# Start-up rework: new channel-to-partition mapping in the input transpose, full-height weight loads, and finer cuts of the first two chunks

A Trainium2 kernel in Tile, reviewed for correctness before it was run.

## The reference

~~~python
import numpy as np
def setup_inputs():
    B, S, D = (16, 2048, 1024)
    return {'x': np.random.randn(B, S, D).astype(np.float32), 'w': np.random.randn(D, D).astype(np.float32), 'decay': (0.9 * np.random.rand(D) + 0.05).astype(np.float32)}
def reference(x, w, decay):
    B, S, D = x.shape
    xw = x @ w
    out = np.zeros_like(xw)
    out[:, 0, :] = xw[:, 0, :].copy()
    for t in range(1, S):
        out[:, t, :] = decay[None, :] * out[:, t - 1, :] + xw[:, t, :]
    return out.astype(np.float32)
import numpy as _np_drawn
_drawn = setup_inputs
def setup_inputs():
    _np_drawn.random.seed(47498954)
    return _drawn()
~~~

## The kernel before

This version passed the check below.

~~~python
import dataclasses
from contextlib import ExitStack
import concourse.bass as bass
import concourse.tile as tile
from concourse import mybir
from concourse._compat import with_exitstack
from concourse.masks import make_identity
FP32 = mybir.dt.float32
BF16 = mybir.dt.bfloat16
ALU = mybir.AluOpType
def _ap(ap_obj: bass.AP, new_ap, extra_offset=0):
    return dataclasses.replace(
        ap_obj,
        ap=[list(p) for p in new_ap],
        offset=ap_obj.offset + extra_offset,
    )
@with_exitstack
def kernel_body(
    ctx: ExitStack,
    tc: tile.TileContext,
    x: bass.AP,
    w: bass.AP,
    decay: bass.AP,
    out: bass.AP,
):
    nc = tc.nc
    pin = tc.keep_in_program_order
    B, S, D = x.shape
    assert w.shape == (D, D)
    NQ = 4
    P = 32
    CQ = D // NQ
    K = CQ // P
    M = K // 2
    TL = 512
    NJ = TL // P
    NC = S // TL
    R = K // 2
    CH = D // 2
    CR = CH // NQ
    const = ctx.enter_context(tc.tile_pool(name="const", bufs=1))
    sb = ctx.enter_context(tc.tile_pool(name="sb", bufs=1))
    psp = ctx.enter_context(tc.tile_pool(name="psp", bufs=1, space=bass.MemoryType.PSUM))
    turns = {}
    def ring(pool, name, count, shape, dtype=FP32):
        i = turns[name] = turns.get(name, -1) + 1
        return pool.tile(shape, dtype, name=f"{name}{i % count}")
    def quad(q):
        return slice(q * P, (q + 1) * P)
    chunks = [(b, c * TL) for b in range(B) for c in range(NC)]
    nch = len(chunks)
    groups = [[c, c + 1] for c in range(0, nch, 2)]
    for g in groups:
        assert chunks[g[0]][0] == chunks[g[1]][0]
    dec = const.tile([128, K], FP32, name="dec")
    squares = [const.tile([128, K], FP32, name="squares")]
    wsb = const.tile([128, K, K, NQ, P], BF16, name="wsb")
    wcols = wsb.rearrange("p k (h r) q i -> p k h q r i", h=2)
    def ot_tile(nj):
        return ring(sb, "ot", 4, [128, nj, CR])
    xb_of = {}
    xw_of = {}
    xt_of = {}
    def load(c, q, j0=0, j1=NJ):
        b, t0 = chunks[c]
        if c not in xb_of:
            xb_of[c] = ring(sb, "xb", 3, [128, NJ, CQ], BF16)
        pin(nc.gpsimd.dma_start(
            out=xb_of[c][quad(q), j0:j1],
            in_=_ap(x, [[D, P], [P * D, j1 - j0], [1, CQ]],
                    (b * S + t0 + j0 * P) * D + q * CQ)))
    def turn(c, j0=0, j1=NJ, m0=0, m1=M):
        if c not in xw_of:
            xw_of[c] = ring(sb, "xw", 2, [128, M, NJ, P, 2], BF16)
        src = xb_of[c][:, j0:j1].rearrange("p j c -> p (j c)").bitcast(FP32)
        dst = xw_of[c].rearrange("p m j i e -> p (m j i e)").bitcast(FP32)
        pin(nc.vector.transpose(
            out=dst.rearrange("p (m j i) -> p j m i", m=M, i=P)[:, j0:j1, m0:m1],
            in_=src.rearrange("p (j m c) -> p j m c", m=M, c=P)[:, :, m0:m1]))
    def part(c, copy, m0, m1, j0=0, j1=NJ):
        if c not in xt_of:
            xt_of[c] = ring(sb, "xt", 5, [128, M, 2, TL], BF16)
        src = xw_of[c][:, m0:m1, j0:j1].rearrange("p m j i e -> p m e (j i)")
        pin(copy(out=xt_of[c][:, m0:m1, :, j0 * P:j1 * P], in_=src))
    def matmul(ps, n, k, xt, t0=0, t1=TL, start=0, pairs=None):
        if pairs is None:
            rhs = xt[:, k // 2, k % 2, t0:t1]
        else:
            rhs = pairs[:, k // 2, t0 // P:t1 // P, :, k % 2].rearrange("p j i -> p (j i)")
        lhs = wsb[:, k, n].rearrange("p q i -> p (q i)")
        return pin(nc.tensor.matmul(
            out=ps[:, t0 % ps.shape[1]:][:, 0:t1 - t0],
            lhsT=lhs,
            rhs=rhs,
            start=(k == 0 and t0 == start),
            stop=(k == K - 1),
        ))
    last = {}
    class Tile:
        def __init__(self, g, n, ps, outlets):
            self.b, self.t0 = chunks[g[0]]
            self.T = TL * len(g)
            self.n, self.ps, self.outlets = n, ps, outlets
            self.paired = n % R != R - 1
            if len(tiles) in flips or len(tiles) - len(slots) in flips:
                self.paired = not self.paired
            self.turn = len(tiles)
            self.lot = sum(t.paired for t in tiles)
            self.prev = None if self.t0 == 0 else last[n]
            if self.t0 + self.T < S:
                last[n] = const.tile([128, 1], FP32, name=f"keep{n}", bufs=2)
                self.keep = last[n]
            else:
                self.keep = None
        @property
        def so(self):
            if not hasattr(self, "held"):
                self.held = sb.tile([128, 2 * TL + 2], FP32, name=f"so{self.turn % 4}")
            return self.held
        def decayed(self, *srcs):
            h = ring(sb, "h", 4, [128, TL])[:, 0:self.T // 2]
            size = self.T // 2 // len(srcs)
            for i, src in enumerate(srcs):
                pin(nc.scalar.activation(
                    out=h[:, i * size:(i + 1) * size], in_=src,
                    func=mybir.ActivationFunctionType.Copy,
                    scale=dec[:, self.n:self.n + 1]))
            return h
        def parts(self):
            return self.ps if isinstance(self.ps, tuple) else (self.ps,)
        def pair(self):
            if self.paired:
                self.copy()
                self.odd()
                self.zero()
                self.join()
        def copy(self):
            self.xs = sb.tile([128, 2 * TL], FP32, name=f"xs{self.lot % 3}")[:, 0:self.T]
            size = self.T // len(self.parts())
            for i, ps in enumerate(self.parts()):
                pin(nc.scalar.copy(out=self.xs[:, i * size:(i + 1) * size], in_=ps))
        def odd(self):
            size = self.T // len(self.parts())
            self.g = self.decayed(*[ps[:, 0:size:2] for ps in self.parts()])
        def zero(self):
            if self.prev is None:
                pin(nc.gpsimd.memset(self.so[:, 1:2], 0.0))
            else:
                pin(nc.scalar.copy(out=self.so[:, 1:2], in_=self.prev))
        def join(self):
            odds = self.xs[:, 1:self.T:2]
            pin(nc.gpsimd.tensor_tensor(out=odds, in0=self.g, in1=odds, op=ALU.add))
        def scan(self):
            T, n, so = self.T, self.n, self.so
            if self.paired:
                pin(nc.vector.tensor_tensor_scan(
                    out=so[:, 3:T + 2:2],
                    data0=squares[-1][:, n:n + 1].to_broadcast([128, T // 2]),
                    data1=self.xs[:, 1:T:2],
                    initial=0.0 if self.prev is None else self.prev,
                    op0=ALU.mult,
                    op1=ALU.add,
                ))
            else:
                size = T // len(self.parts())
                for i, ps in enumerate(self.parts()):
                    self.run(ps, i * size, size)
        def run(self, ps, t, size):
            n, so = self.n, self.so
            if t:
                before = so[:, t + 1:t + 2]
            else:
                before = 0.0 if self.prev is None else self.prev
            return pin(nc.vector.tensor_tensor_scan(
                out=so[:, t + 2:t + 2 + size],
                data0=dec[:, n:n + 1].to_broadcast([128, size]),
                data1=ps,
                initial=before,
                op0=ALU.mult,
                op1=ALU.add,
            ))
        def scan_half(self, half):
            size = self.T // 2
            self.run(self.ps[half], half * size, size)
        def complete(self):
            if self.paired:
                self.even()
                self.fill()
            if self.keep is not None:
                self.save()
        def even(self):
            self.h = self.decayed(self.so[:, 1:self.T + 1:2])
        def late(self, half):
            size = self.T // 2
            t = half * size
            h = ring(sb, "h", 4, [128, TL])[:, 0:size // 2]
            pin(nc.scalar.activation(
                out=h, in_=self.so[:, t + 1:t + size + 1:2],
                func=mybir.ActivationFunctionType.Copy,
                scale=dec[:, self.n:self.n + 1]))
            pin(nc.gpsimd.tensor_tensor(
                out=self.so[:, t + 2:t + size + 2:2], in0=h,
                in1=self.xs[:, t:t + size:2], op=ALU.add))
        def fill(self):
            T = self.T
            pin(nc.gpsimd.tensor_tensor(
                out=self.so[:, 2:T + 2:2], in0=self.h, in1=self.xs[:, 0:T:2], op=ALU.add))
        def save(self):
            pin(nc.scalar.copy(out=self.keep, in_=self.so[:, self.T + 1:self.T + 2]))
        def back(self, half=None):
            n, c0 = self.n, self.n % R * P
            for outlet in self.outlets:
                if half not in (None, outlet.half):
                    continue
                t0, nj = outlet.t0, outlet.nj
                pin(nc.vector.transpose(
                    out=outlet.ot[:, :, c0:c0 + P],
                    in_=self.so[:, 2 + t0:2 + t0 + nj * P].rearrange(
                        "p (i t) -> p i t", t=P)))
                outlet.missing.remove(n)
                if not outlet.missing:
                    outlet.store(self.b, self.t0)
    class Outlet:
        def __init__(self, ns, nj, half=0, queues=(nc.sync,), pieces=1):
            self.pieces = pieces
            self.ns, self.missing, self.half = ns, set(ns), half
            self.nj, self.t0, self.queues = nj, half * nj * P, queues
            self.ot = ot_tile(nj)
        def store(self, b, t0):
            n0 = self.ns[0]
            c0 = n0 % R * P
            size = len(self.ns) * P
            nj = self.nj // self.pieces
            for j in range(0, self.nj, nj):
                for i, q in enumerate((0, 2, 1, 3)):
                    pin(self.queues[i % len(self.queues)].dma_start(
                        out=_ap(out, [[D, P], [P * D, nj], [1, size]],
                                (b * S + t0 + self.t0 + j * P) * D
                                + n0 // R * CH + q * CR + c0),
                        in_=self.ot[quad(q), j:j + nj, c0:c0 + size]))
    room = [ot_tile(2 * NJ).rearrange("p j c -> p (j c)") for _ in range(2)]
    size = M * CH
    stage = {(0, 0): room[0][:, 0:size],
             (0, 1): room[0][:, size:size * 3 // 2].bitcast(BF16),
             (1, 0): room[1][:, 0:size // 2].bitcast(BF16),
             (1, 1): room[1][:, size // 2:size].bitcast(BF16)}
    def load_w(queues, h, e):
        for i, q in enumerate((0, 2, 1, 3)):
            pin(queues[i % len(queues)].dma_start(
                out=stage[h, e][quad(q)].rearrange("p (m d) -> p m d", m=M),
                in_=_ap(w, [[2 * D, P], [2 * P * D, M], [1, CH]],
                        (q * CQ + e) * D + h * CH)))
    def settle(h, e, m, copy, r0=0, r1=R):
        src = stage[h, e][:, m * CH:(m + 1) * CH]
        pin(copy(out=wcols[:, 2 * m + e, h][:, :, r0:r1],
                 in_=src.rearrange("p (q r i) -> p q r i", q=NQ, r=R)[:, :, r0:r1]))
    wide = const.tile([128, TL], FP32, name="wide")
    idle = wide[:, 0:TL // 2].bitcast(BF16)
    spare = ring(psp, "spare", 1, [128, TL])
    rows = const.tile([128, 2, P], FP32, name="rows")
    seed = const.tile([128, 128], FP32, name="seed")
    load_w((nc.sync, nc.scalar), 0, 0)
    pin(nc.vector.memset(wide, 0.0))
    pin(nc.vector.memset(seed, 0.0))
    pin(nc.scalar.copy(out=seed[:, 0:1], in_=wide[:, 0:1]))
    gate = const.tile([128, 128], BF16, name="gate")
    pin(nc.vector.memset(gate, 0.0))
    def spin(count, by, on):
        for _ in range(count):
            pin(nc.tensor.matmul(out=spare, lhsT=by, rhs=on, start=True, stop=True))
    spin(5, seed, wide)
    H = NJ // 2
    cuts = (((0, H + 2), (H + 2, NJ)), ((0, H), (H, NJ)))
    cols = const.tile([128, 2, P], FP32, name="cols")
    def load_half(i):
        for q in range(NQ):
            load(i // 2, q, *cuts[i // 2][i % 2])
    def spin_on(q):
        pin(nc.scalar.copy(out=gate[quad(q), 0:1], in_=xb_of[0][quad(q), 0, 0:1]))
        spin(1, gate, idle)
    def load_part(i):
        load_w((nc.gpsimd,), *((0, 1), (1, 0), (1, 1))[i])
    def part_one(i, copy):
        part(i // 8, copy, i % 4, i % 4 + 1, *cuts[i // 8][i // 4 % 2])
    def settle_one(i, copy, *heads):
        settle(i // 8, i // 4 % 2, i % 4, copy, *heads)
    def await_settled(i):
        mark = const.tile([128, 1], BF16, name=f"mark{i}")
        h, e, m = i // 8, i // 4 % 2, i % 4
        pin(nc.gpsimd.tensor_copy(out=mark, in_=wsb[:, 2 * m + e, h * R, 0, 0:1]))
    def load_decays(i):
        pin(nc.vector.memset(rows, 0.0))
        for q in range(NQ):
            pin(nc.sync.dma_start(
                out=rows[q * P:q * P + R],
                in_=_ap(decay, [[P, R], [CH, 2], [1, P]], q * CR)))
    def decays(i):
        pin(nc.vector.transpose(out=cols, in_=rows))
        pin(nc.vector.tensor_copy(
            out=dec.rearrange("p (h r) -> p h r", h=2), in_=cols[:, :, 0:R]))
        square(0)
    def square(i):
        pin(nc.vector.tensor_tensor(
            out=squares[-1][:, 0:K], in0=dec, in1=dec, op=ALU.mult))
    def square_again(i):
        squares.append(ring(psp, "spare1", 1, [128, TL]))
        pin(nc.scalar.copy(out=squares[1][:, 0:K], in_=squares[0]))
    ident = const.tile([128, 128], FP32, name="ident")
    def identity(i):
        pin(nc.gpsimd.memset(ident, 0.0))
        pin(nc.gpsimd.affine_select(
            out=ident, in_=ident, compare_op=ALU.not_equal, fill=1.0, base=0,
            pattern=[[-1, 128]], channel_multiplier=1))
    finals = ()
    shared = []
    def bank(name, count):
        return ring(psp, name, count, [128, R, 128])
    def cross(rs, some, where):
        for i in some:
            for r in rs:
                t = 2 + i * 128
                pin(nc.tensor.transpose(
                    out=where[i][:, r], in_=tiles[len(slots) - R + r].so[:, t:t + 128], identity=ident))
    def finale():
        late, both = ring(psp, "ps", 3, [128, TL]), ring(psp, "ps", 3, [128, 2 * TL])
        seven, end = ring(psp, "spare", 1, [128, TL]), ring(psp, "ps", 3, [128, TL])
        shared.append(both[:, 0:TL].rearrange("p (r t) -> p r t", r=R))
        return ((both[:, 0:TL // 2], late[:, TL // 2:TL]),
                (seven[:, 0:TL // 2], (both[:, TL:TL * 5 // 4], end[:, 0:TL // 4])))
    def half_of(n, half, ks=range(K)):
        ps = finals[n % R - 2][half]
        t = half * (TL // 2)
        for k in ks:
            matmul(ps, n, k, xt_of[nch - 1], t, t + TL // 2, t)
    def piece(t0, t1, ks):
        return [matmul(finals[1][1][t0 * 4 // TL - 2], K - 1, k, xt_of[nch - 1], t0, t1, t0)
                for k in ks]
    def scan_piece(t0, t1):
        return tiles[-1].run(finals[1][1][t0 * 4 // TL - 2], t0, t1 - t0)
    def ending(i):
        b, t0 = chunks[-1]
        wides = [ring(sb, *spot, [128, NQ, R, P])
                 for spot in (("xb", 3), ("xb", 3), ("xb", 3), ("h", 4))]
        def take(i, copy, src, r0=0, r1=R):
            return pin(copy(out=wides[i].rearrange("p q r i -> p r q i")[:, r0:r1],
                     in_=src[i][:, r0:r1].rearrange("p r (q i) -> p r q i", q=NQ)))
        def leave(i):
            pin(nc.sync.dma_start(
                out=_ap(out, [[D, 128], [1, CH]], (b * S + t0 + i * 128) * D + CH),
                in_=wides[i].rearrange("p q r i -> p (q r i)")))
        act, dve = nc.scalar.copy, nc.vector.tensor_copy
        top = R - 1
        low = {0: bank("spare1", 1)}
        end = TL * 3 // 4
        def apart(these, those):
            for one in these:
                for other in those:
                    tc.declare_no_dep(one.ins, other.ins, reason="they stand in different banks or columns")
        cross((1, 2, 0), (0,), low)
        piece(TL // 2, end, range(0, 2))
        take(0, act, low, 0, top)
        high = {0: bank("spare", 1)}
        cross((top,), (0,), high)
        take(0, act, high, top)
        leave(0)
        low[1] = shared[0]
        cross((1, 2, 0, top), (1,), low)
        copy = take(1, act, low)
        leave(1)
        apart(piece(TL // 2, end, range(2, K)), [copy])
        apart([scan_piece(TL // 2, end)], [copy])
        piece(end, TL, range(K))
        scan_piece(end, TL)
        low.update({2: bank("ps", 3), 3: bank("spare1", 1)})
        high.update({2: bank("spare", 1), 3: bank("ps", 3)})
        cross((1, 2, 0), (2,), low)
        cross((top,), (2,), high)
        cross((1, 2, 0), (3,), low)
        cross((top,), (3,), high)
        for i in (2, 3):
            one = take(i, act, low, 0, top)
            other = take(i, dve, high, top)
            apart([other], [one])
            leave(i)
    slots = [(g, n) for g in groups[:-1] for n in range(K)]
    slots += [([c], n) for c in groups[-1] for n in range(K)]
    tiles = []
    def turn_and_load(c):
        turn(c)
        if 2 <= c < nch - 3:
            loads.extend((c + 3, q) for q in range(NQ))
    loads = [(c, q) for c in (2, 3, 4) for q in range(NQ)]
    deeds = {
        "P": lambda s: tiles[s % len(slots)].pair(),
        "S": lambda s: tiles[s % len(slots)].scan(),
        "C": lambda s: tiles[s % len(slots)].complete(),
        "B": lambda s: tiles[s % len(slots)].back(),
        "T": turn_and_load,
        "X": lambda c: part(c, nc.scalar.copy, 0, 2),
        "Y": lambda c: part(c, nc.scalar.copy, 2, M),
        "x": lambda c: part(c, nc.vector.tensor_copy, 0, 2),
        "y": lambda c: part(c, nc.vector.tensor_copy, 2, M),
        "W": lambda i: settle_one(i, nc.vector.tensor_copy),
        "w": lambda i: settle_one(i, nc.scalar.copy),
        "M": load_half,
        "U": load_part,
        "Q": lambda i: settle_one(i, nc.vector.tensor_copy, 0, R // 2),
        "q": lambda i: settle_one(i, nc.scalar.copy, R // 2, R),
        "r": await_settled,
        "E": lambda i: turn(i // 8, *cuts[i // 8][i // 4 % 2], i % 4, i % 4 + 1),
        "F": lambda i: part_one(i, nc.vector.tensor_copy),
        "G": lambda i: part_one(i, nc.scalar.copy),
        "K": spin_on,
        "R": load_decays,
        "D": decays,
        "d": square_again,
        "I": identity,
        "V": ending,
        "l": lambda s: tiles[s % len(slots)].late(0),
        "m": lambda s: tiles[s % len(slots)].late(1),
        "p": lambda s: tiles[s % len(slots)].copy(),
        "g": lambda s: tiles[s % len(slots)].odd(),
        "z": lambda s: tiles[s % len(slots)].zero(),
        "j": lambda s: tiles[s % len(slots)].join(),
        "a": lambda s: tiles[s % len(slots)].scan_half(0),
        "b": lambda s: tiles[s % len(slots)].scan_half(1),
        "h": lambda s: tiles[s % len(slots)].even(),
        "c": lambda s: tiles[s % len(slots)].fill(),
        "k": lambda s: tiles[s % len(slots)].save(),
        "A": lambda s: tiles[s % len(slots)].back(0),
        "Z": lambda s: tiles[s % len(slots)].back(1),
        "L": lambda i: load(*loads.pop(0)) if loads else None,
    }
    agenda = {
        -99: "M0 U0 M1 M2 M3 U1 U2 w0 W1 w2 W3 K3 E0 E1 G0 E2 G1 E3 F2 G3 Q4 q4 W5 W6 W7 E4 E5 G4 E6 G5 E7 F6 G7 R E8 E9 G8 E10 G9 E11 F10 G11 E12 L E13 G12 L E14 G13 E15 L F14 G15 D",
        0: "",
        1: "",
        2: "",
        3: "W8 S1 p0 L g0 w9 z0 W12 W13 r8 w10 w11 p2 W14 L W15 L r15 z2 g2 L j0 j2",
        4: "",
        5: "S3 d L S0 p4 h0 k3 L c0 S2 g4 B3 L",
        6: "T2 B1 k0 p5 L g5 j4 B0 T3 h2 L k1 X2 L c2 k2 Y2 j5 S4 z5",
        7: "L p6 g6 L z4 L S7",
        8: "",
        9: "B2 X3 j6 h4 Y3 c4 S5 z6 h5 p8 c5 L g8 k4 k7 L S6 h6",
        10: "k5 T4",
        11: "L p9 c6 g9 B4 T5 p10 z8 j8 g10 B5",
        12: "L S8 Y4 B7 h8 j9 S9 L z9 L c8 S11 L k6 h9 p12",
        13: "g12 B8 L c9 L",
        14: "j12 B9 X4 j10 S12 z12",
        15: "X5 S13 L B11 p14 L h12 B6 L Y5 g14",
        16: "z10 c12 S10 T6 h10 c10 j14 B10 S14 p16 p15 z14 g15 g16 h14 j15 c14 B12",
        17: "S15 B13 Y6 j16 L z15 S16",
        18: "z17 T7 h15 B14 c15 z18 p17 B15 g17",
        19: "z16 p18 g18 j18 Y7 L",
        20: "h16 j17 c16 L S18 h18 X6 L p20 k18 g20 S19 k16 c18 S17",
        21: "h17 B16",
        22: "T8 X7 c17 j20 k17 z20 B17 L S20 p21 L",
        23: "g21 B18 k20 p22 B19 z21 h20 k19 g22 j21 j22 S21 S23",
        24: "",
        25: "S22 c20 L z22 h21 c21 Y8 p24",
        26: "g24 h22 T9 L",
        27: "B20 p25 B21 c22 B23 z24 p26 L g26 k22 j24 g25 k23 j25 B22 j26 k21 S24 X8 S25 z26 S26 h24 z25 h25 S27",
        28: "Y9 c24 B24 c25 B27 h26 c26",
        29: "L p28 X9 L p29 g28 B26 j28",
        30: "T10 S28 g29 X10 p30 B25 L",
        31: "S31 B31 L",
        32: "z28 z29 L h28 j29 g30 L j30 L L c28 S30 S29 B28",
        33: "h29 L",
        34: "p32 g32 c29 z30",
        35: "p33 j32 h30 B29 c30 S32 g33 j33 L L z32 Y10 p34 g34 T11 h32 X11 j34 L z33 B30 S33 h33 c32",
        36: "z34 L S35 L k32 p36 S34 c33 h34 T12",
        37: "k34",
        38: "k35 g36 L B35 k33 p37 g37 j36 B32 c34 L Y11 j37 S36 B33 L",
        39: "S37",
        40: "T13 z36 p38 z37 B34 L Y12 g38 S39 k36 L L j38 h36 X12 c36 h37 c37 B36 Y13 p40 z38 S38 B37",
        41: "g40 p41 k39 B39 T14 z40 g41",
        42: "",
        43: "j40 k38",
        44: "h38 c38 p42 k37 S40 L g42 z41 j41 j42 X13 S41 L S43",
        45: "L B38 h40 c40 X14 S42 B40 z42 L",
        46: "L h41 c41 p44 g44 h42 B41 p45 z44 j44 S44 g45 L h44 c42 p46 g46 B42 z45 z46 B43 j45 S45",
        47: "h45 Y14 j46 S46",
        48: "c44 h46 p48 S47 c45 c46 g48 B44 B45 B47 j48 B46 z48",
        -20: "z-20",
        -19: "p-20 g-20",
        -18: "j-20 S-19 S-20 k-19 B-19",
        -17: "h-20 k-20 c-20 S-18 k-18",
        -16: "I S-17 B-20 p-16 g-16 j-16",
        -15: "z-15 k-17 B-18 z-16",
        -14: "p-15 g-15 B-17 z-14 j-15",
        -13: "p-14 S-16 g-14 j-14 S-15 h-16 k-16 c-16",
        -12: "S-13 h-15 k-15 c-15 S-14 k-13",
        -11: "p-12 B-13 h-14 B-15 g-12 c-14 k-14 B-16",
        -10: "j-12 B-14 z-12 S-12 z-10 S-11",
        -9: "p-10 k-12 g-10 h-12 B-11 j-10 k-11",
        -8: "S-9 c-12 S-10 k-9",
        -7: "z-7 B-12 h-10 k-10 B-9 c-10 S-8",
        -6: "p-7 g-7 B-10 j-7 B-8",
        -5: "S-7 S-6 h-7 c-7",
        -4: "z-4 S-5 A-7",
        -3: "p-4 A-6 g-4 A-5 Z-7 Z-6 Z-5 j-4",
        -2: "a-3 S-4 l-4 m-4 a-2",
        -1: "a-1 b-3 b-2 V",
    }
    flips = (1, 13, 15, -19, -18, -11, -8, -6, -3, -2)
    later = {}
    begun = {"T": 12, "X": 11, "Y": 11}
    for c in range(5, nch):
        first = c // 2 * K
        ahead = (7, 6, 4) if c % 2 else (11, 10, 8)
        for letter, a in zip("TXY", ahead):
            if c >= begun[letter]:
                later.setdefault(first - a, []).append(f"{letter}{c}")
    def usual(s):
        paired = [t.paired for t in tiles]
        do = [f"P{s}"] if paired[s] else []
        if paired[s - 1]:
            do.append(f"S{s - 1}")
        if not paired[s]:
            do.append(f"S{s}")
        do.append(f"C{s - 1}")
        if paired[s - 2]:
            do.append(f"B{s - 2}")
        if not paired[s - 1]:
            do.append(f"B{s - 1}")
        return do + later.get(s, []) + ["L"] * (2 if len(loads) > NQ else 1)
    def rest(s):
        do = [f"S{s - 1}"] if tiles[s - 1].paired else []
        do.append(f"C{s - 1}")
        if tiles[s - 2].paired:
            do.append(f"B{s - 2}")
        return do + [f"B{s - 1}"] + later.get(s, []) + ["L"] * len(loads)
    def perform(do):
        for deed in do:
            deeds[deed[0]](int(deed[1:] or 0))
    perform(agenda[-99].split())
    spares = [spare] + [ring(psp, "spare1", 1, [128, TL])]
    for step, (g, n) in enumerate(slots):
        T = TL * len(g)
        left = step - len(slots)
        if n % R == 0:
            ns, nj = range(n, n + R), T // P
            if left == -2 * R:
                outlets = [Outlet(ns, H, half) for half in range(2)]
            else:
                pieces = 1 if left < -7 * R else nj // NJ
                outlets = [Outlet(ns, nj, pieces=pieces)]
        if left == -R:
            outlets = []
        if step == 0:
            heads = [ring(psp, "ps", 3, [128, T]) for _ in range(3)]
            firsts = [ps[:, 0:TL] for ps in heads] + [spares[0]]
            seconds = [ps[:, TL:T] for ps in heads] + [spares[1]]
            for j0, j1 in cuts[0]:
                for e in range(2):
                    for k in range(e, K, 2):
                        for i in range(R):
                            matmul(firsts[i], i, k, xt_of[0], j0 * P, j1 * P, j0 * P,
                                   pairs=None if e else xw_of[0])
            Q = cuts[1][0][1] * P
            for k0 in range(0, K, 2):
                for i in range(R):
                    for k in (k0, k0 + 1):
                        matmul(seconds[i], i, k, xt_of[1], 0, Q,
                               pairs=xw_of[1] if k0 < 4 else None)
            for i in range(R):
                for k in range(K):
                    matmul(seconds[i], i, k, xt_of[1], Q, TL, Q,
                           pairs=xw_of[1] if i < 2 else None)
        if step < R:
            ps = heads[n] if n < 3 else tuple(spares)
        else:
            if step == K + 1:
                ps = nexts
            elif step == R + 1:
                ps = fives
            elif left >= -2:
                finals = finals if left == -1 else finale()
                ps = finals[left + 2]
            elif len(g) == 2 or n % R < 3:
                ps = ring(psp, "ps", 3, [128, T])
            else:
                ps = ring(psp, "spare", 1, [128, TL])
            if step == K + 2:
                for k in range(K):
                    matmul(nexts[1], n - 1, k, xt_of[g[1]], pairs=None if k < M else xw_of[g[1]])
            todo = [(k, l) for k in range(K) for l in range(len(g))]
            if step == R:
                todo = []
                fives = ring(psp, "ps", 3, [128, T])
                for e in range(2):
                    for i, one in enumerate((ps, fives)):
                        for k in range(e, K, 2):
                            for l in range(len(g)):
                                matmul(one[:, l * TL:(l + 1) * TL], n + i, k, xt_of[g[l]])
            elif step == R + 1:
                todo = []
            elif step < K:
                todo.sort(key=lambda kl: kl[0] % 2)
            elif step == K:
                todo = []
                nexts = (ring(psp, "spare", 1, [128, TL]), ring(psp, "ps", 3, [128, T])[:, TL:T])
                for k0 in (0, M):
                    for i, one in enumerate((ps[:, 0:TL], nexts[0])):
                        for k in range(k0, k0 + M):
                            matmul(one, n + i, k, xt_of[g[0]])
                for k in range(K):
                    matmul(ps[:, TL:2 * TL], n, k, None, pairs=xw_of[g[1]])
            elif step == K + 1:
                todo = []
            if left == -2:
                for m, half in ((n, 0), (n + 1, 0), (n, 1)):
                    half_of(m, half)
            if left >= -2:
                todo = []
            if 40 <= step < 180:
                pin(nc.tensor.nop(hint="room", nofuse=True))
            for k, l in todo:
                matmul(ps[:, l * TL:(l + 1) * TL], n, k, xt_of[g[l]])
        if left == -3:
            ps = (ps[:, 0:TL // 2], ps[:, TL // 2:TL])
        tiles.append(Tile(g, n, ps, outlets))
        do = agenda.get(step, agenda.get(left) if left >= -20 else None)
        if do is None:
            do = usual(step)
        else:
            do = do.split()
            if left == -20:
                do = rest(step) + do
        perform(do)
    assert not loads
_INS = ['x', 'w', 'decay']
_OUTS = [((16, 2048, 1024), 'float32')]
def kernel(**inputs):
    import numpy as _np
    import concourse.bacc as _bacc
    import concourse.tile as _tile
    from concourse import mybir as _mybir
    from concourse.bass_utils import run_bass_kernel_spmd as _run
    nc = _bacc.Bacc("TRN2", target_bir_lowering=False, num_devices=1)
    arrays, args = {}, []
    for name in _INS:
        a = _np.ascontiguousarray(inputs[name])
        if a.dtype.kind in "iu":
            a = a.astype(_np.int64)
        arrays[f"in_{name}_dram"] = a
        args.append(nc.dram_tensor(f"in_{name}_dram", a.shape, _mybir.dt.from_np(a.dtype), kind="ExternalInput").ap())
    for i, (shape, dtype) in enumerate(_OUTS):
        dt = _mybir.dt.from_np(_np.dtype(dtype))
        args.append(nc.dram_tensor(f"out_{i}_dram", shape, dt, kind="ExternalOutput").ap())
    with _tile.TileContext(nc) as tc:
        kernel_body(tc, *args)
    r = _run(nc, [arrays], core_ids=[0])
    got = tuple(r.results[0][f"out_{i}_dram"] for i in range(len(_OUTS)))
    return got[0]
~~~

## The change

The change deals input channels to partitions in runs of eight pairs, so that one weight DMA can fill all 128 partitions with sixteen equal outer blocks instead of needing one DMA per 32-partition quad. The DVE transpose picks up the matching channel order through its source access pattern. Weights can then be loaded in smaller pieces, with half of the first block cast on the way in. The first two chunks of `x` are cut into five lots, and the prologue agenda and first matmuls are reordered so that the tensor engine starts sooner.

~~~diff
--- before.py
+++ after.py
@@ -37,8 +37,10 @@
     NC = S // TL
     R = K // 2
     CH = D // 2
     CR = CH // NQ
+    IH = 4
+    IL = P // IH
     const = ctx.enter_context(tc.tile_pool(name="const", bufs=1))
     sb = ctx.enter_context(tc.tile_pool(name="sb", bufs=1))
     psp = ctx.enter_context(tc.tile_pool(name="psp", bufs=1, space=bass.MemoryType.PSUM))
     turns = {}
@@ -74,10 +76,11 @@
             xw_of[c] = ring(sb, "xw", 2, [128, M, NJ, P, 2], BF16)
         src = xb_of[c][:, j0:j1].rearrange("p j c -> p (j c)").bitcast(FP32)
         dst = xw_of[c].rearrange("p m j i e -> p (m j i e)").bitcast(FP32)
         pin(nc.vector.transpose(
-            out=dst.rearrange("p (m j i) -> p j m i", m=M, i=P)[:, j0:j1, m0:m1],
-            in_=src.rearrange("p (j m c) -> p j m c", m=M, c=P)[:, :, m0:m1]))
+            out=dst.rearrange("p (m j a c) -> p m (j a) c", m=M, j=NJ, c=IL)[
+                :, m0:m1, j0 * IH:j1 * IH],
+            in_=src.rearrange("p (j a m c) -> p m (j a) c", a=IH, m=M, c=IL)[:, m0:m1]))
     def part(c, copy, m0, m1, j0=0, j1=NJ):
         if c not in xt_of:
             xt_of[c] = ring(sb, "xt", 5, [128, M, 2, TL], BF16)
         src = xw_of[c][:, m0:m1, j0:j1].rearrange("p m j i e -> p m e (j i)")
@@ -239,28 +242,33 @@
                                 + n0 // R * CH + q * CR + c0),
                         in_=self.ot[quad(q), j:j + nj, c0:c0 + size]))
     room = [ot_tile(2 * NJ).rearrange("p j c -> p (j c)") for _ in range(2)]
     size = M * CH
-    stage = {(0, 0): room[0][:, 0:size],
-             (0, 1): room[0][:, size:size * 3 // 2].bitcast(BF16),
+    early = room[0][:, 0:size // 2]
+    stage = {(0, 1): room[0][:, size:size * 3 // 2].bitcast(BF16),
              (1, 0): room[1][:, 0:size // 2].bitcast(BF16),
              (1, 1): room[1][:, size // 2:size].bitcast(BF16)}
-    def load_w(queues, h, e):
-        for i, q in enumerate((0, 2, 1, 3)):
-            pin(queues[i % len(queues)].dma_start(
-                out=stage[h, e][quad(q)].rearrange("p (m d) -> p m d", m=M),
-                in_=_ap(w, [[2 * D, P], [2 * P * D, M], [1, CH]],
-                        (q * CQ + e) * D + h * CH)))
+    stage[0, 0] = room[0][:, 0:size].bitcast(BF16)[:, size:2 * size]
+    def spot(h, e, m, count=1):
+        place = early if (h, e) == (0, 0) and m < 2 else stage[h, e]
+        return place[:, m * CH:(m + count) * CH]
+    def load_w(queue, h, e, m, count=1):
+        for i in range(m, m + count):
+            pin(queue.dma_start(
+                out=spot(h, e, i),
+                in_=_ap(w, [[2 * M * IL * D, NQ * IH], [2 * D, IL], [1, CH]],
+                        (2 * IL * i + e) * D + h * CH)))
     def settle(h, e, m, copy, r0=0, r1=R):
-        src = stage[h, e][:, m * CH:(m + 1) * CH]
+        src = spot(h, e, m)
         pin(copy(out=wcols[:, 2 * m + e, h][:, :, r0:r1],
                  in_=src.rearrange("p (q r i) -> p q r i", q=NQ, r=R)[:, :, r0:r1]))
     wide = const.tile([128, TL], FP32, name="wide")
     idle = wide[:, 0:TL // 2].bitcast(BF16)
     spare = ring(psp, "spare", 1, [128, TL])
     rows = const.tile([128, 2, P], FP32, name="rows")
     seed = const.tile([128, 128], FP32, name="seed")
-    load_w((nc.sync, nc.scalar), 0, 0)
+    load_w(nc.sync, 0, 0, 0)
+    load_w(nc.scalar, 0, 0, 1)
     pin(nc.vector.memset(wide, 0.0))
     pin(nc.vector.memset(seed, 0.0))
     pin(nc.scalar.copy(out=seed[:, 0:1], in_=wide[:, 0:1]))
     gate = const.tile([128, 128], BF16, name="gate")
@@ -269,20 +277,26 @@
         for _ in range(count):
             pin(nc.tensor.matmul(out=spare, lhsT=by, rhs=on, start=True, stop=True))
     spin(5, seed, wide)
     H = NJ // 2
-    cuts = (((0, H + 2), (H + 2, NJ)), ((0, H), (H, NJ)))
+    cuts = (((0, 12), (12, NJ)), ((0, 5), (5, 10), (10, NJ)))
+    lots = [(c, *cut) for c in range(2) for cut in cuts[c]]
     cols = const.tile([128, 2, P], FP32, name="cols")
     def load_half(i):
         for q in range(NQ):
-            load(i // 2, q, *cuts[i // 2][i % 2])
+            load(lots[i][0], q, *lots[i][1:])
     def spin_on(q):
         pin(nc.scalar.copy(out=gate[quad(q), 0:1], in_=xb_of[0][quad(q), 0, 0:1]))
         spin(1, gate, idle)
     def load_part(i):
-        load_w((nc.gpsimd,), *((0, 1), (1, 0), (1, 1))[i])
+        h, e, m, count = i // 8, i // 4 % 2, i % 4, 2 if i < 8 else 4
+        load_w(nc.gpsimd, h, e, m, count)
+    def turn_one(i):
+        c, j0, j1 = lots[i // 4]
+        turn(c, j0, j1, i % 4, i % 4 + 1)
     def part_one(i, copy):
-        part(i // 8, copy, i % 4, i % 4 + 1, *cuts[i // 8][i // 4 % 2])
+        c, j0, j1 = lots[i // 4]
+        part(c, copy, i % 4, i % 4 + 1, j0, j1)
     def settle_one(i, copy, *heads):
         settle(i // 8, i // 4 % 2, i % 4, copy, *heads)
     def await_settled(i):
         mark = const.tile([128, 1], BF16, name=f"mark{i}")
@@ -406,9 +420,9 @@
         "U": load_part,
         "Q": lambda i: settle_one(i, nc.vector.tensor_copy, 0, R // 2),
         "q": lambda i: settle_one(i, nc.scalar.copy, R // 2, R),
         "r": await_settled,
-        "E": lambda i: turn(i // 8, *cuts[i // 8][i // 4 % 2], i % 4, i % 4 + 1),
+        "E": turn_one,
         "F": lambda i: part_one(i, nc.vector.tensor_copy),
         "G": lambda i: part_one(i, nc.scalar.copy),
         "K": spin_on,
         "R": load_decays,
@@ -431,9 +445,9 @@
         "Z": lambda s: tiles[s % len(slots)].back(1),
         "L": lambda i: load(*loads.pop(0)) if loads else None,
     }
     agenda = {
-        -99: "M0 U0 M1 M2 M3 U1 U2 w0 W1 w2 W3 K3 E0 E1 G0 E2 G1 E3 F2 G3 Q4 q4 W5 W6 W7 E4 E5 G4 E6 G5 E7 F6 G7 R E8 E9 G8 E10 G9 E11 F10 G11 E12 L E13 G12 L E14 G13 E15 L F14 G15 D",
+        -99: "M0 U2 U4 U6 M1 M2 M3 M4 U8 U12 w0 W1 K3 E0 E1 E2 w2 w3 E3 G0 F2 G1 W4 W5 F3 W6 W7 E4 G4 E5 E6 G5 E7 F6 G7 R E8 E9 E10 G10 E11 F11 G8 E12 E13 E14 G14 E15 F15 G9 L E16 G16 E17 G12 L F17 E18 G18 E19 G13 L F19 D",
         0: "",
         1: "",
         2: "",
         3: "W8 S1 p0 L g0 w9 z0 W12 W13 r8 w10 w11 p2 W14 L W15 L r15 z2 g2 L j0 j2",
@@ -557,14 +571,15 @@
                     for k in range(e, K, 2):
                         for i in range(R):
                             matmul(firsts[i], i, k, xt_of[0], j0 * P, j1 * P, j0 * P,
                                    pairs=None if e else xw_of[0])
-            Q = cuts[1][0][1] * P
-            for k0 in range(0, K, 2):
-                for i in range(R):
-                    for k in (k0, k0 + 1):
-                        matmul(seconds[i], i, k, xt_of[1], 0, Q,
-                               pairs=xw_of[1] if k0 < 4 else None)
+            for j0, j1 in cuts[1][:2]:
+                for k0 in range(0, K, 2):
+                    for i in range(R):
+                        for k in (k0, k0 + 1):
+                            matmul(seconds[i], i, k, xt_of[1], j0 * P, j1 * P, j0 * P,
+                                   pairs=xw_of[1] if k0 < 4 else None)
+            Q = cuts[1][2][0] * P
             for i in range(R):
                 for k in range(K):
                     matmul(seconds[i], i, k, xt_of[1], Q, TL, Q,
                            pairs=xw_of[1] if i < 2 else None)
~~~

## The check

The check is the build for the chip, then a run in the instruction-level simulator with its race detector on. The run must end, and the outputs must be finite and agree with the reference within bounds. The ways it can end:

A. it passes
B. a data race: two accesses to the same memory (SBUF, PSUM or DRAM) that nothing orders, a PSUM bank conflict among them
C. a semaphore race: a wait that different increments can meet, or an increment or clear that is not ordered with a wait and can change what the wait sees
D. deadlock or hang: instructions wait on each other for ever, whether the build finds the cycle, the simulator stops, or the run times out
E. NaN or inf turns up in an output or on the way
F. wrong values: finite, but they differ from the reference by more than the check allows
G. a read of memory that was never written or still holds another tile's data, or an access out of bounds
H. the build refuses the kernel: no space, an operand or instruction that the hardware rules do not allow, or a check of the builder such as low-precision accumulation
I. the chip stops the program with an error

## The review, before the run

**Channel mapping (highest risk).** The contraction is right only if `turn` and `load_w` give each partition the same channel.
- The source `"p (j a m c) -> p m (j a) c"` has fp32 pair index `a*32 + m*8 + c`.
- A 32×32 block takes 32 consecutive stream elements. Those are four `a` by eight `c` for one `j`, so partition `q*32 + a*8 + c` receives channel `q*256 + 64a + 16m + 2c + e`.
- On the output, `a*8 + c` is just time `i`, so `xw` keeps its `[m, j, i, e]` layout.
- `load_w` reads row `64*(4q+a) + 2c + 16i + e`, from `[[2*M*IL*D, NQ*IH], [2*D, IL], [1, CH]]` and offset `(2*IL*i + e)*D`. With `i` = m the rows agree.
- `turn_and_load` and `turn_one` both call `turn`, so every chunk uses this mapping. `part` and `matmul` need no change.

**Access-pattern legality.**
- `(j a)` merges on both sides: 128 = 4·32 in the source, 32 = 4·8 in the destination. That leaves partition plus three free dims, as before.
- The innermost run is now 8 instead of 32. This is safe if the transpose works on the flattened stream, which the old strided `[j, m, 32]` call already suggests. A builder check on the last dim would refuse it.

**DMA shapes.** `out=spot(h, e, i)` is `[128, 512]`, while `in_` is `[16, 8, 512]`. Element counts agree at 65,536, and order agrees because partition = 8·(4q+a)+c. The Trainium skill's "DMA: Bandwidth & Descriptors" page advises putting partition blocking on the DRAM side, which this does. It also derives the engine count from the two sides' outer dims separately; 128 and 16 give 16. A strict shape-equality assertion is the remaining risk.

**Staging memory.** In fp32 columns of `room[0]`:
- `early` is 0–1023, holding m = 0, 1 of (0,0) as fp32.
- `stage[0, 0]` is 1024–2047 seen as bf16, with only m = 2, 3 used (1536–2047).
- `stage[0, 1]` is 2048–3071.

Nothing overlaps. `spot` selects the same view for the load and for `settle`. The sync and scalar loads do not cast; the casting loads go through gpsimd. The comprehension variable `spot` in `ending` is local and does not disturb the function.

**Coverage of the prologue.**
- Weights: two direct loads, then U2, U4, U6 (two pieces each) and U8, U12 (four each), 16 in all. Settles 0–7 are in the prologue and 8–15 in step 3.
- Inputs: M0–M4 cover the five lots.
- Turns: E0–E19 all appear once.
- Parts: 0–3, 4–7, 8–11, 12–15 and 16–19 each appear once as F or G.
- Three `L` deeds before and after, so `assert not loads` and the later `xb` order are unchanged.

**First matmuls and PSUM.** Cuts are 0–384 and 384–512 for chunk 0, and 0–160, 160–320 and 320–512 for chunk 1. In each bank all eight k finish for one cut before the next cut's `start`. As the Trainium skill's "PSUM — Partial Sum Buffer" page states, `first_mm` clears written-bits and leaves data, so finished columns survive. Each cut's first k is 0 with `t0 == start`, and each cut stops at k = 7. For chunk 1, `Q = cuts[1][2][0] * P` is 320, so no column is missed or counted twice.

**Ordering and slots.** Every producer in agenda -99 is traced before the step 0 matmuls, so Tile sees the dependencies through `xw`, `xt` and `wsb`. No prologue instruction on ACT, DVE or gpsimd needs a result from the first real matmuls. The prologue uses two `xw`, two `xt` and at most three `xb` slots, all fresh, so pinned order makes no slot cycle. `room[0]` is rewritten only by the outlet made at step 8, after all its settles are traced. The `declare_no_dep` pairs are untouched.

**Numerics.** Casting half of the (0,0) block in the DMA instead of the copy still rounds to bf16. Only the summation order over channels changes.

Least trust: the differently shaped operands of the new `load_w` DMA, then the transpose's inner run of 8.

A 0.74, B 0.03, C 0.01, D 0.04, E 0.01, F 0.05, G 0.02, H 0.09, I 0.01.
Forecast: A.

## The result

The version passed the check.

## An earlier try

An earlier version of this change read memory that it had not written, or went out of bounds:

~~~text
RuntimeError: Attempt to read data for sbuf tensor xt1_160 (id: 22) accessed memory that's partially uninitialized
~~~

From that version to this one:

~~~diff
--- before.py
+++ after.py
@@ -288,7 +288,7 @@
         pin(nc.scalar.copy(out=gate[quad(q), 0:1], in_=xb_of[0][quad(q), 0, 0:1]))
         spin(1, gate, idle)
     def load_part(i):
-        h, e, m, count = i // 8, i // 4 % 2, i % 4, 2 if i < 4 else 4
+        h, e, m, count = i // 8, i // 4 % 2, i % 4, 2 if i < 8 else 4
         load_w(nc.gpsimd, h, e, m, count)
     def turn_one(i):
         c, j0, j1 = lots[i // 4]
@@ -446,7 +446,7 @@
         "L": lambda i: load(*loads.pop(0)) if loads else None,
     }
     agenda = {
-        -99: "M0 U2 U4 M1 M2 M3 M4 U8 U12 w0 W1 K3 E0 E1 E2 w2 w3 E3 G0 F2 G1 W4 W5 F3 W6 W7 E4 G4 E5 E6 G5 E7 F6 G7 R E8 E9 E10 G10 E11 F11 E12 E13 E14 G14 E15 F15 L E16 G16 E17 L F17 E18 G18 E19 L F19 D",
+        -99: "M0 U2 U4 U6 M1 M2 M3 M4 U8 U12 w0 W1 K3 E0 E1 E2 w2 w3 E3 G0 F2 G1 W4 W5 F3 W6 W7 E4 G4 E5 E6 G5 E7 F6 G7 R E8 E9 E10 G10 E11 F11 G8 E12 E13 E14 G14 E15 F15 G9 L E16 G16 E17 G12 L F17 E18 G18 E19 G13 L F19 D",
         0: "",
         1: "",
         2: "",
~~~

## Why

**Coverage of `xt` decides, and the earlier try shows it.** That version stopped with `sbuf tensor xt1_160 (id: 22) accessed memory that's partially uninitialized`. Only `part` writes an `xt` tile, through the deeds F and G in the prologue. Slot `xt1` is first taken by chunk 1, whose lots are `(0, 5), (5, 10), (10, NJ)`. They own deeds 8–11, 12–15 and 16–19, since `part_one` uses `lots[i // 4]` and `i % 4`.

The earlier agenda had parts 10, 11, 14, 15 and 16–19 for chunk 1, but not 8, 9, 12 or 13. So m = 0 and 1 were never written for time columns 0 to 319.

The matmuls of step 0 do not notice. For those columns they pass `pairs=xw_of[1] if k0 < 4 else None`, so k = 0..3 read `xw`. From column 320 on, lot 4 is complete. The first full read in code order is at step 4, in the `step == R` block: `matmul(one[:, l * TL:(l + 1) * TL], n + i, k, xt_of[g[l]])`. With l = 1 and k = 0 it takes all 512 columns. The message does not name the reader; this is counted from the code.

The passing version adds `G8`, `G9`, `G12` and `G13`, each after the E deed with the same number. The other edit, `2 if i < 8 else 4` together with `U6`, leaves the weight coverage as it was. `U4` alone used to load four pieces; now `U4` and `U6` load two each. It cannot have cured an error on an `xt` tile. Taking the new count without `U6` would leave pieces 2 and 3 of block (0, 1) unloaded before `W6` and `W7` read them (not run).

**Channel mapping.** Partition q·32 + a·8 + c must hold channel q·256 + 64a + 16m + 2c + e on both sides. `turn` gets it from `"p (j a m c) -> p m (j a) c"`. `load_w` gets it from strides `[2 * M * IL * D, NQ * IH], [2 * D, IL]` and offset `(2 * IL * i + e) * D`. All chunks go through `turn`, so the steady state uses the same order. The agreement with the reference supports this. Swapping the `a` and `m` strides on one side only would give finite wrong sums (not run).

**Weight staging.** In fp32 columns of `room[0]`, `early` takes 0–1023. The used half of `stage[0, 0]` takes 1536–2047, and `stage[0, 1]` takes 2048–3071. `spot` picks the place for both the load and `settle`, so Tile orders each copy after its DMA. The slot passes to another tile only with the outlet made at step 8, and the last settle that reads `room[0]`, `W7`, is traced in the prologue. The two uncast loads are on sync and scalar; the casting ones are on gpsimd.

**PSUM.** In the new loop over `cuts[1][:2]`, all eight k of one cut finish in a bank before the next cut's `start`, which clears written-bits but not data. With the cut loop inside the k loop, on a chip the second start would clear the bits of a partial sum, and the first cut's next matmul would overwrite it (not run). `Q = cuts[1][2][0] * P` is 320, so the cuts meet.

**Not settled.** The error margin and any gain in speed are not shown. The new transpose pattern, DMA form and cuts were run only together. The failed try stopped before any comparison of values, so it says nothing for or against the mapping.

## On a chip

The simulator accepted a transpose whose innermost pattern dimension has 8 elements on both sides, but how the chip's transpose streams such a pattern is open. The Trainium skill's "VectorE: DVE Perf Modes" page says that this transpose works in 32×32 blocks, but not how such a pattern fills them. Whether the start-up is faster on a chip rests on nothing shown.

## The review in hindsight

The forecast was right, and the step that bears on the earlier failure is the prologue count: "Parts: 0–3, 4–7, 8–11, 12–15 and 16–19 each appear once as F or G." Applied to the earlier agenda, the same count finds 8, 9, 12 and 13 missing. The mapping equation also held: both sides give channel q·256 + 64a + 16m + 2c + e, which the passing comparison supports.

The review named the operand shapes of `load_w` and the transpose's inner run as the places of least trust, and gave an unwritten read 0.02. For this version that was right: the parts had been counted, and the simulator accepted both doubtful patterns. Coverage is what had broken in the earlier try.

The review listed the parts but did not say who needs parts 8, 9, 12 and 13. Because `pairs=xw_of[1] if k0 < 4 else None` bypasses them in step 0, they look dispensable. Their first reader is the `step == R` block four steps later. Naming that reader would have shown why the count mattered.

## What to carry to other kernels

When a hand-written schedule is cut into more pieces, list every piece that each tile needs and tick it against the schedule. Then find the first reader that takes the tile whole. A bypass that lets early readers use another buffer can hide a missing copy until a later step, as happened in the earlier try with `xt` of chunk 1. When a permutation of the contraction axis is changed, write the channel as a formula of partition and block for both operands and compare the two.
